# A change to a kernel

A Trainium2 kernel in Tile. Each change is traced through the code before it is run; then its result is given, and at the end why.

## The inputs

From the reference program:

~~~python
D_MODEL = 2048
BATCH = 1
SEQ = 256
DEPTH = 2
N_MIXERS = 3
N_HGRN_LAYERS = (DEPTH + N_MIXERS - 1) // N_MIXERS
DEEPNORM_ALPHA = (2 * DEPTH) ** 0.25
DEEPNORM_BETA = (8 * DEPTH) ** -0.25
LN_EPS = 1e-5
RMS_EPS = 1e-6
ROPE_THETA = 500000.0
ROPE_FRACTION = 4
HG_HEAD_DIM = 128
HG_HEADS = D_MODEL // HG_HEAD_DIM
HG_CHUNK = 64
NSA_HEAD_DIM = 128
NSA_HEADS = D_MODEL // NSA_HEAD_DIM
NSA_KV_GROUPS = 4
CMP_BLOCK = 32
CMP_STRIDE = 16
CMP_HIDDEN = 256
SLC_BLOCK = 64
SLC_TOPK = 16
NSA_WINDOW = 512
NSA_Q_BLOCK = 64
FORCE_BONUS = 1.0e4
SWA_HEAD_DIM = 64
SWA_HEADS = D_MODEL // SWA_HEAD_DIM
SWA_KV_HEADS = 4
SWA_WINDOW = 128
HG_IN = 4 * D_MODEL
NSA_IN = NSA_HEADS * NSA_HEAD_DIM + 6 * NSA_KV_GROUPS * NSA_HEAD_DIM + 3 * NSA_HEADS + D_MODEL
SWA_IN = SWA_HEADS * SWA_HEAD_DIM + 2 * SWA_KV_HEADS * SWA_HEAD_DIM + D_MODEL
kernel_name = "hybrid_hgrn2_nsa_swa_sink_deepnorm"
F32 = jnp.float32
_drawn_inputs = setup_inputs
def setup_inputs(seed: int = 0) -> dict:
    key = jax.random.key(seed)
    ks = iter(jax.random.split(key, 48))
    D = D_MODEL
    def dense(fan_in, fan_out, scale=1.0):
        return jax.random.normal(next(ks), (fan_in, fan_out), F32) * (fan_in ** -0.5) * scale
    def gain(n):
        return 1.0 + 0.02 * jax.random.normal(next(ks), (n,), F32)
    def small(shape):
        return 0.02 * jax.random.normal(next(ks), shape, F32)
    x = jax.random.normal(next(ks), (BATCH, SEQ, D), F32)
    positions = (jax.random.randint(next(ks), (BATCH, 1), 0, 4096, dtype=jnp.int32)
                 + jnp.arange(SEQ, dtype=jnp.int32)[None, :])
    hgrn_lb_logits = 0.5 * jax.random.normal(next(ks), (N_HGRN_LAYERS, D), F32)
    cmp_in = CMP_BLOCK * NSA_HEAD_DIM
    return {
        "x": x,
        "positions": positions,
        "hgrn_lb_logits": hgrn_lb_logits,
        "l0_w_in": dense(D, HG_IN),
        "l0_g_norm": gain(D),
        "l0_w_out": dense(D, D, DEEPNORM_BETA),
        "l0_ln_g": gain(D),
        "l0_ln_b": small((D,)),
        "l1_w_in": dense(D, NSA_IN),
        "l1_cmp_pos_k": small((CMP_BLOCK, NSA_HEAD_DIM)),
        "l1_cmp_w1_k": dense(cmp_in, CMP_HIDDEN),
        "l1_cmp_w2_k": dense(CMP_HIDDEN, NSA_HEAD_DIM),
        "l1_cmp_pos_v": small((CMP_BLOCK, NSA_HEAD_DIM)),
        "l1_cmp_w1_v": dense(cmp_in, CMP_HIDDEN),
        "l1_cmp_w2_v": dense(CMP_HIDDEN, NSA_HEAD_DIM),
        "l1_w_out": dense(D, D, DEEPNORM_BETA),
        "l1_ln_g": gain(D),
        "l1_ln_b": small((D,)),
        "l2_w_in": dense(D, SWA_IN),
        "l2_sinks": 0.5 * jax.random.normal(next(ks), (SWA_HEADS,), F32),
        "l2_w_out": dense(D, D, DEEPNORM_BETA),
        "l2_ln_g": gain(D),
        "l2_ln_b": small((D,)),
        "l3_w_in": dense(D, HG_IN),
        "l3_g_norm": gain(D),
        "l3_w_out": dense(D, D, DEEPNORM_BETA),
        "l3_ln_g": gain(D),
        "l3_ln_b": small((D,)),
    }
def setup_inputs(seed=0):
    import zlib
    import numpy as np
    out = dict(_drawn_inputs(seed))
    spreads = {}
    factors = {'l0_g_norm': 8.0,
     'l0_ln_g': 2.789,
     'l0_ln_b': 2.793,
     'l1_cmp_pos_k': 8.0,
     'l1_cmp_w1_k': 5.047,
     'l1_cmp_w2_k': 4.818,
     'l1_cmp_pos_v': 35.147,
     'l1_ln_g': 8.414,
     'l1_ln_b': 8.214}
    for name, (base, spread) in spreads.items():
        noise = np.random.default_rng([zlib.crc32(name.encode()), seed]).standard_normal(out[name].shape)
        drawn = base * np.exp(spread * noise) if base else spread * noise
        out[name] = __import__('jax').numpy.asarray(drawn.astype(out[name].dtype))
    for name, factor in factors.items():
        out[name] = (out[name] * factor).astype(out[name].dtype)
    return out
~~~

## The kernel

This version passes the check below.

~~~python
import math
from contextlib import ExitStack
import concourse.bass as bass
import concourse.tile as tile
from concourse import mybir
from concourse._compat import with_exitstack
F32 = mybir.dt.float32
F32R = mybir.dt.float32r
I32 = mybir.dt.int32
AF = mybir.ActivationFunctionType
OP = mybir.AluOpType
AX = mybir.AxisListType
PSUM = bass.MemoryType.PSUM
DRAM = bass.MemoryType.DRAM
D = 2048
S = 256
NT = S // 128
KT = D // 128
KG = KT // 4
DEPTH = 2
ALPHA = (2 * DEPTH) ** 0.25
LN_EPS = 1e-5
RMS_EPS = 1e-6
SCALE = 128.0 ** -0.5
NEG = -1.0e30
NB = S // 16 - 1
ORDER = list(range(7)) + list(range(14, 6, -1))
AHEAD = 300
WARM = 8
PT = 2
INV_FREQ = [1.0, 0.44036659598350525, 0.1939227432012558, 0.08539710193872452,
            0.03760603070259094, 0.016560440883040428, 0.007292664609849453,
            0.0032114461064338684, 0.0014142135623842478, 0.0006227724370546639,
            0.00027424818836152554, 0.00012076973507646471, 5.3182957344688475e-05,
            2.34199997066753e-05, 1.0313385246263351e-05, 4.541670477919979e-06]
TP1 = 6.28125
TP2 = 254.0 / 2 ** 17
TP3 = 2 * math.pi - TP1 - TP2
ROUND = 12582912.0
BLOCKS = list(range(16)) + list(range(31, 15, -1))
C_Q, C_KC, C_VC, C_KS, C_VS, C_KW, C_VW, C_G, C_Z = (
    0, 2048, 2560, 3072, 3584, 4096, 4608, 5120, 5168)
@with_exitstack
def trunk(ctx, tc, a, out):
    nc = tc.nc
    pe, act, dve, pool = nc.tensor, nc.scalar, nc.vector, nc.gpsimd
    x = a["x"].rearrange("o s d -> (o s) d")
    xt = a["xT"].rearrange("(k p) s -> p k s", p=128)
    y = out.rearrange("o s d -> (o s) d")
    consts = ctx.enter_context(tc.tile_pool(name="consts", bufs=1))
    acts = ctx.enter_context(tc.tile_pool(name="acts", bufs=4))
    wts = ctx.enter_context(tc.tile_pool(name="wts", bufs=5, side="right"))
    pj = ctx.enter_context(tc.tile_pool(name="pj", bufs=4, space=PSUM))
    mx = ctx.enter_context(tc.tile_pool(name="mx", bufs=4, space=PSUM))
    dram = ctx.enter_context(tc.tile_pool(name="dram", bufs=1, space=DRAM))
    norm0 = dram.tile([S, D], F32, name="norm0")
    def pjb(shape):
        return pj.tile(shape, F32, name="pjb", tag="pjb")
    def mxb(shape):
        return mx.tile(shape, F32, name="mxb", tag="mxb")
    def split(hi, lo, src):
        act.activation(hi, src, AF.Copy)
        dve.tensor_tensor(lo, src, hi.bitcast(F32), op=OP.subtract)
    ident = consts.tile([128, 128], F32, name="ident")
    pool.memset(ident, 1.0)
    pool.affine_select(ident, ident, pattern=[[-1, 128]], compare_op=OP.is_equal, fill=0.0,
                       base=0, channel_multiplier=1)
    class Pair:
        def __init__(self, name):
            self.hi = [acts.tile([128, 4, S], F32R, name=name + "h") for _ in range(KG)]
            self.lo = [acts.tile([128, 4, S], F32R, name=name + "l") for _ in range(KG)]
        def put(self, g, t, src):
            c = slice(128 * t, 128 * (t + 1))
            split(self.hi[g][:, :, c], self.lo[g][:, :, c], src)
        def at(self, k, c):
            return self.hi[k // 4][:, k % 4, c], self.lo[k // 4][:, k % 4, c]
    def load(w, j, c0, n):
        raw = slot([128, 2, n], F32, "wr", 3, 1)
        nc.sync.dma_start(raw, w[256 * j:256 * (j + 1), c0:c0 + n].rearrange("(k p) n -> p k n", p=128))
        return raw
    def weights(w, j, c0, n):
        return parts(load(w, j, c0, n))
    wide = ExitStack()
    extra = [None]
    turn = {}
    def widen():
        extra[0] = wide.enter_context(tc.tile_pool(name="wide", bufs=3, side="right"))
    def narrow():
        wide.close()
        extra[0] = None
    widen()
    def slot(shape, dtype, name, n, more):
        turn[name] = i = (turn.get(name, -1) + 1) % (n + more)
        p, b = (extra[0], more) if extra[0] and i >= n else (wts, n)
        return p.tile(shape, dtype, name=name, tag=name, bufs=b)
    def parts(raw):
        hi = slot(list(raw.shape), F32R, "wh", 5, 3)
        lo = slot(list(raw.shape), F32R, "wl", 5, 3)
        with tc.high_priority(AHEAD):
            split(hi, lo, raw)
        return hi, lo
    def tok_step(ps, xs, k, t, wh, wl):
        xh, xl = xs.at(k, slice(128 * t, 128 * (t + 1)))
        pe.matmul(ps, xh, wh, start=(k == 0), stop=False)
        pe.matmul(ps, xh, wl, start=False, stop=False)
        pe.matmul(ps, xl, wh, start=False, stop=(k == KT - 1))
    def project(xs, w, c0, also=None, n=512):
        ps = [pjb([128, n]) for _ in range(NT)]
        for j in range(KT // 2):
            hi, lo = weights(w, j, c0, n)
            for kk in range(2):
                for t in range(NT):
                    tok_step(ps[t], xs, 2 * j + kk, t, hi[:, kk], lo[:, kk])
            if also:
                also(j)
        return ps
    def project_by_tile(xs, w, c0, after):
        ps = [pjb([128, 512]) for _ in range(NT)]
        ws = [weights(w, j, c0, 512) for j in range(KT // 2)]
        for t in range(NT):
            for k in range(KT):
                hi, lo = ws[k // 2]
                tok_step(ps[t], xs, k, t, hi[:, k % 2], lo[:, k % 2])
            after(t, ps[t])
    def project_t(xs, w, c0, before=None):
        ps = [pjb([128, 2, S]) for _ in range(2)]
        for j in range(KT // 2):
            hi, lo = before(j) if before else weights(w, j, c0, 512)
            for kk in range(2):
                k = 2 * j + kk
                xh, xl = xs.at(k, slice(0, S))
                for b in range(4):
                    o = ps[b // 2][:, b % 2]
                    c = slice(128 * b, 128 * (b + 1))
                    pe.matmul(o, hi[:, kk, c], xh, start=(k == 0 and b % 2 == 0), stop=False,
                              skip_group_check=True)
                    pe.matmul(o, hi[:, kk, c], xl, start=False, stop=False, skip_group_check=True)
                    pe.matmul(o, lo[:, kk, c], xh, start=False, stop=(k == KT - 1),
                              skip_group_check=True)
        return ps
    def transposed(src):
        ps = mxb([128, 4, 128])
        for i in range(4):
            pe.transpose(ps[:, i], src[:, i], ident)
        return ps
    halves = consts.tile([128, 16], F32, name="halves")
    same = consts.tile([128, 128], I32, name="same")
    lvl = consts.tile([128, 4, NT, 64], I32, name="lvl")
    tri = consts.tile([128, NT, 128], F32, name="tri")
    cmask = consts.tile([128, NT, 16], F32, name="cmask")
    lb = consts.tile([128, KT], F32, name="lb")
    oml = consts.tile([128, KT], F32, name="oml")
    cc = consts.tile([128, NT, 32], F32, name="cc")
    ss = consts.tile([128, NT, 32], F32, name="ss")
    g0c = consts.tile([128, KT], F32, name="g0c")
    b0c = consts.tile([128, KT], F32, name="b0c")
    def rsqrt(o, v):
        pool.tensor_tensor(o, v, halves[:, :v.shape[1]], op=OP.pow)
    def columns(p, src):
        r = p.tile([KT, 128], F32, name="rows")
        nc.gpsimd.dma_start(r, src)
        ps = mxb([128, KT])
        pe.transpose(ps, r, ident[:KT, :KT])
        return ps
    def masks(p):
        pool.memset(halves, -0.5)
        vf = p.tile([128, 128], F32, name="vf")
        pool.memset(vf, 1.0)
        v = vf.rearrange("p (b j) -> p b j", j=8)
        pool.affine_select(v, v, pattern=[[-8, 16], [0, 8]], compare_op=OP.is_ge, fill=0.0,
                           base=0, channel_multiplier=1)
        pool.affine_select(v, v, pattern=[[8, 16], [1, 8]], compare_op=OP.is_ge, fill=0.0,
                           base=0, channel_multiplier=-1)
        dve.tensor_copy(same, vf)
        lvf = p.tile([128, 4, NT, 64], F32, name="lvf")
        pool.memset(lvf, 1.0)
        for i in range(4):
            m = 8 << i
            for t in range(NT):
                v = lvf[:, i, t].rearrange("p (b j) -> p b j", j=m)
                pool.affine_select(v, v, pattern=[[-2 * m, 64 // m], [0, m]], compare_op=OP.is_ge, fill=0.0,
                                   base=-m * t, channel_multiplier=1)
                pool.affine_select(v, v, pattern=[[2 * m, 64 // m], [0, m]], compare_op=OP.is_ge, fill=0.0,
                                   base=m - 1 + m * t, channel_multiplier=-1)
        dve.tensor_copy(lvl, lvf)
        lt = p.tile([128, 3, KT], F32, name="lt")
        dve.tensor_copy(lt[:, 0], columns(p, a["hgrn_lb_logits"].rearrange("l (h d) -> (l h) d", d=128)))
        dve.tensor_tensor(lt[:, 1], lt[:, 0], lt[:, 0], op=OP.subtract)
        act.activation(lt[:, 1], lt[:, 1], AF.Exp)
        dve.reciprocal(lt[:, 2], lt[:, 1])
        dve.tensor_tensor(lt[:, 2], lt[:, 1], lt[:, 2], op=OP.mult)
        dve.tensor_tensor(lb, lt[:, 2], lt[:, 2], op=OP.subtract)
        dve.tensor_scalar(oml, lb, -1.0, 1.0, op0=OP.mult, op1=OP.add)
    def tables(p):
        dve.tensor_copy(g0c, columns(p, a["l0_ln_g"].rearrange("(k d) -> k d", d=128)))
        dve.tensor_copy(b0c, columns(p, a["l0_ln_b"].rearrange("(k d) -> k d", d=128)))
        ti = p.tile([128, NT], I32, name="ti")
        pool.iota(ti, pattern=[[0, NT]], base=0, channel_multiplier=1)
        dve.tensor_scalar(ti[:, 1:2], ti[:, 1:2], 120, None, op0=OP.bitwise_xor)
        tp = p.tile([128, NT], F32, name="tp")
        dve.tensor_copy(tp, ti)
        dve.tensor_scalar(tp[:, 1:2], tp[:, 1:2], 128.0, None, op0=OP.add)
        tr = p.tile([128, NT, 128], I32, name="tr")
        pool.iota(tr[:, 0], pattern=[[1, 128]], base=0, channel_multiplier=0)
        pool.iota(tr[:, 1].rearrange("p (b j) -> p b j", j=8), pattern=[[-8, 16], [1, 8]], base=248,
                  channel_multiplier=0)
        trf = p.tile([128, NT, 128], F32, name="trf")
        dve.tensor_copy(trf, tr)
        last = p.tile([128, 16], F32, name="last")
        for i, n in enumerate(ORDER + [10 ** 6]):
            pool.memset(last[:, i:i + 1], 16.0 * n + 31.0)
        for t in range(NT):
            dve.tensor_scalar(tri[:, t], trf[:, t], tp[:, t:t + 1], NEG, op0=OP.is_gt, op1=OP.mult)
            dve.tensor_scalar(cmask[:, t], last, tp[:, t:t + 1], NEG, op0=OP.is_gt, op1=OP.mult)
        pi = p.tile([128, NT], I32, name="pi")
        nc.gpsimd.dma_start(pi, a["positions"].rearrange("o (t p) -> p (o t)", p=128))
        pf = p.tile([128, NT], F32, name="pf")
        dve.tensor_copy(pf, pi)
        fr = p.tile([128, 16], F32, name="fr")
        for i, f in enumerate(INV_FREQ):
            pool.memset(fr[:, i:i + 1], f)
        ang = p.tile([128, NT, 16], F32, name="ang")
        kr = p.tile([128, NT, 16], F32, name="kr")
        sn = p.tile([128, NT, 16], F32, name="sn")
        for t in range(NT):
            dve.tensor_scalar(ang[:, t], fr, pf[:, t:t + 1], None, op0=OP.mult)
        dve.tensor_scalar(kr, ang, 1.0 / (2 * math.pi), ROUND, op0=OP.mult, op1=OP.add)
        dve.tensor_scalar(kr, kr, ROUND, None, op0=OP.subtract)
        for c in (TP1, TP2, TP3):
            dve.scalar_tensor_tensor(ang, kr, -c, ang, op0=OP.mult, op1=OP.add)
        dve.tensor_scalar(ang, ang, 3.1415925, -3.1415925, op0=OP.min, op1=OP.max)
        act.activation(ss[:, :, 16:32], ang, AF.Sin)
        act.activation(sn, ang, AF.Sin, scale=0.5)
        dve.tensor_scalar(ss[:, :, 0:16], ss[:, :, 16:32], -1.0, None, op0=OP.mult)
        dve.tensor_tensor(sn, sn, sn, op=OP.mult)
        for c in (0, 16):
            dve.tensor_scalar(cc[:, :, c:c + 16], sn, -2.0, 1.0, op0=OP.mult, op1=OP.add)
    w0 = a["l0_w_in"]
    xT = Pair("a")
    with tc.tile_pool(name="start", bufs=4) as start:
        idle = start.tile([128, 128], F32, name="idle", bufs=1)
        dve.memset(idle, 0.0)
        ps = mxb([128, 128])
        for _ in range(WARM):
            pe.matmul(ps, idle, idle, start=True, stop=True)
        loaded = {}
        def fetch(j):
            xr = start.tile([128, 2, S], F32, name="xr")
            raw = slot([128, 2, 512], F32, "wr", 3, 1)
            for c in (slice(0, 1), slice(1, 2)) if j == 0 else (slice(0, 2),):
                nc.sync.dma_start(xr[:, c], xt[:, 2 * j:2 * j + 2][:, c])
                nc.sync.dma_start(raw[:, c], w0[256 * j:256 * (j + 1), D:D + 512].rearrange(
                    "(k p) n -> p k n", p=128)[:, c])
            loaded[j] = xr, raw
        def before(j):
            if j == 0:
                fetch(0)
                fetch(1)
            if j + 2 < KT // 2:
                fetch(j + 2)
            xr, raw = loaded.pop(j)
            hi, lo = slot([128, 2, 512], F32R, "wh", 5, 3), slot([128, 2, 512], F32R, "wl", 5, 3)
            xh, xl = (v[j // 2][:, 2 * (j % 2):2 * (j % 2) + 2] for v in (xT.hi, xT.lo))
            for c in (slice(0, 1), slice(1, 2)) if j == 0 else (slice(0, 2),):
                split(xh[:, c], xl[:, c], xr[:, c])
                split(hi[:, c], lo[:, c], raw[:, c])
            return hi, lo
        first = project_t(xT, w0, D, before=before)
    with tc.tile_pool(name="setup", bufs=1) as setup:
        masks(setup)
    oT = Pair("b")
    def recurrence(g, m0, ad, pf, pq):
        f = m0.tile([128, 4, S], F32, name="f")
        kf = m0.tile([128, 4, S], F32, name="kf")
        q0 = m0.tile([128, 4, S], F32, name="q0")
        qf = m0.tile([128, 4, S], F32, name="qf")
        for i in range(2):
            act.activation(f[:, 2 * i:2 * i + 2], pf[i], AF.Sigmoid)
            act.activation(kf[:, 2 * i:2 * i + 2], pf[i], AF.Sigmoid, scale=-1.0)
        for i in range(2):
            act.activation(q0[:, 2 * i:2 * i + 2], pq[i], AF.Copy)
        for h in range(4):
            n = 4 * g + h
            dve.tensor_scalar(f[:, h], f[:, h], oml[:, n:n + 1], lb[:, n:n + 1], op0=OP.mult, op1=OP.add)
            dve.tensor_scalar(kf[:, h], kf[:, h], oml[:, n:n + 1], None, op0=OP.mult)
        wd = m0.tile([128, 4, S], F32, name="wd")
        iw = m0.tile([128, 4, S], F32, name="iw")
        qd = m0.tile([128, 4, S], F32, name="qd")
        dve.tensor_scalar(qd, f, 2.0 ** -27, None, op0=OP.max)
        fb, wb, ib, qb = (v.rearrange("p h (b j) -> p (h b) j", j=8) for v in (qd, wd, iw, qd))
        kb, q0b = (v.rearrange("p h (b j) -> p (h b) j", j=8) for v in (kf, q0))
        pool.memset(wb[:, :, 3:4], 1.0)
        dve.tensor_copy(wb[:, :, 2:5:2], fb[:, :, 3:5])
        dve.tensor_tensor(wb[:, :, 1:6:4], wb[:, :, 2:5:2], fb[:, :, 2:6:3], op=OP.mult)
        dve.tensor_tensor(wb[:, :, 0:7:6], wb[:, :, 1:6:4], fb[:, :, 1:7:5], op=OP.mult)
        dve.tensor_tensor(wb[:, :, 7], wb[:, :, 6], fb[:, :, 7], op=OP.mult)
        dve.reciprocal(iw, wd)
        dve.tensor_tensor(qb[:, :, 0:4], q0b[:, :, 0:4], ib[:, :, 0:4], op=OP.mult)
        dve.tensor_tensor(qb[:, :, 4:8], q0b[:, :, 4:8], wb[:, :, 4:8], op=OP.mult)
        dve.tensor_tensor(wb[:, :, 0:4], kb[:, :, 0:4], wb[:, :, 0:4], op=OP.mult)
        dve.tensor_tensor(wb[:, :, 4:8], kb[:, :, 4:8], ib[:, :, 4:8], op=OP.mult)
        for t in range(NT):
            ps = mxb([128, 4, 128])
            for h in range(4):
                c = slice(128 * t, 128 * (t + 1))
                pe.matmul(ps[:, h], wd[:, h, c], qd[:, h, c], start=True, stop=True)
            dve.copy_predicated(ad[:, t], same[:, None, :].to_broadcast([128, 4, 128]), ps)
        dve.tensor_tensor(qf, q0, f, op=OP.mult)
        fm = f.rearrange("p h s -> p (h s)")
        for i in range(7):
            m = 1 << i
            n = 4 * S // (2 * m)
            fv = fm.rearrange("p (b r) -> p b r", r=2)
            if i < 3:
                qv = qf.rearrange("p h (b r j) -> p (h b) r j", r=2, j=m)
                kv = kf.rearrange("p h (b r j) -> p (h b) r j", r=2, j=m)
                dve.tensor_tensor(qv[:, :, 1], qv[:, :, 1], fv[:, :, 0, None].to_broadcast([128, n, m]),
                                  op=OP.mult)
                dve.tensor_tensor(kv[:, :, 0], kv[:, :, 0], fv[:, :, 1, None].to_broadcast([128, n, m]),
                                  op=OP.mult)
            else:
                nb = 64 // m
                qv = qf.rearrange("p h (t b r j) -> p h t b r j", t=NT, r=2, j=m)
                kv = kf.rearrange("p h (t b r j) -> p h t b r j", t=NT, r=2, j=m)
                ft = fm.rearrange("p (h t b r) -> p h t b r", h=4, t=NT, r=2)
                km = m0.tile([128, 4, nb, 2, m], F32, name="km", bufs=2)
                for t in range(NT):
                    act.activation(km[:, :, :, t], kv[:, :, t, :, t], AF.Copy)
                ps = mxb([128, 4, NT, nb, m])
                for h in range(4):
                    qh = qf[:, h]
                    later = bass.AP(tensor=qh.tensor, offset=qh.offset + m,
                                    ap=[qh.ap[0], [128 - m, NT], [2 * m, nb], [1, m]])
                    pe.matmul(ps[:, h], km[:, h].rearrange("p b r j -> p (b r j)"), later, start=True,
                              stop=True)
                for t in range(NT):
                    dve.copy_predicated(
                        ad[:, t].rearrange("p h (b r j) -> p h b r j", r=2, j=m)[:, :, :, 1 - t],
                        lvl[:, i - 3, t].rearrange("p (b j) -> p b j", j=m)[:, None].to_broadcast(
                            [128, 4, nb, m]), ps[:, :, t])
                    earlier = ft[:, :, t, :, t, None].to_broadcast([128, 4, nb, m])
                    later = ft[:, :, t, :, 1 - t, None].to_broadcast([128, 4, nb, m])
                    if i < 6 or t == 1:
                        dve.tensor_tensor(qv[:, :, t, :, 1 - t], qv[:, :, t, :, 1 - t], earlier, op=OP.mult)
                    if i < 6 or t == 0:
                        dve.tensor_tensor(kv[:, :, t, :, t], kv[:, :, t, :, t], later, op=OP.mult)
            if i < 6:
                fn = m0.tile([128, n], F32, name=f"f{i}")
                dve.tensor_tensor(fn, fv[:, :, 0], fv[:, :, 1], op=OP.mult)
                fm = fn
        ps = mxb([128, 4, 128])
        for h in range(4):
            pe.matmul(ps[:, h], kf[:, h, 0:128], qf[:, h, 128:256], start=True, stop=True)
        ao = m0.tile([128, 4, 128], F32, name="ao")
        act.activation(ao, ps, AF.Copy)
        return ao
    def gated(g, m0, ad, ao, v, gz):
        for t in range(NT):
            po = mxb([128, 4, 128])
            for h in range(4):
                c = slice(128 * h, 128 * (h + 1))
                if t:
                    pe.matmul(po[:, h], ao[:, h], v[:, 0, c], start=True, stop=False)
                pe.matmul(po[:, h], ad[:, t, h], v[:, t, c], start=not t, stop=True)
            sq = m0.tile([128, 4, 128], F32, name="sq")
            st = m0.tile([128, 3, 4], F32, name="st", bufs=2)
            act.activation(sq, po, AF.Square)
            dve.tensor_reduce(st[:, 0], sq, axis=AX.X, op=OP.add)
            dve.tensor_scalar(st[:, 1], st[:, 0], 1.0 / 128, RMS_EPS, op0=OP.mult, op1=OP.add)
            rsqrt(st[:, 2], st[:, 1])
            og = m0.tile([128, 4, 128], F32, name="og")
            for h in range(4):
                dve.scalar_tensor_tensor(og[:, h], po[:, h], st[:, 2, h:h + 1], gz[:, t, h], op0=OP.mult,
                                         op1=OP.mult)
            oT.put(g, t, transposed(og))
    with tc.tile_pool(name="m0", bufs=1) as m0:
        ad = m0.tile([128, NT, 4, 128], F32, name="ad")
        pool.memset(ad, 0.0)
        for g in range(4):
            c0 = 512 * g
            pf = project_t(xT, w0, D + c0) if g else first
            pq = project_t(xT, w0, c0)
            ao = recurrence(g, m0, ad, pf, pq)
            pv = project(xT, w0, 2 * D + c0)
            v = m0.tile([128, NT, 512], F32, name="v")
            for t in range(NT):
                act.activation(v[:, t], pv[t], AF.Copy)
            gn = m0.tile([128, 512], F32, name="gn")
            nc.gpsimd.dma_start(gn, a["l0_g_norm"][None, c0:c0 + 512].to_broadcast([128, 512]))
            pz = project(xT, w0, 3 * D + c0)
            gz = m0.tile([128, NT, 4, 128], F32, name="gz")
            for t in range(NT):
                z = gz[:, t].rearrange("p h d -> p (h d)")
                act.activation(z, pz[t], AF.Silu)
                pool.tensor_tensor(z, z, gn, op=OP.mult)
            gated(g, m0, ad, ao, v, gz)
    with tc.tile_pool(name="more", bufs=1) as more:
        tables(more)
    def moments(p, hb, stats, t):
        mv = p.tile([128, 4], F32, name="mv")
        dve.bn_aggr(mv[:, 0:2], stats[:, t])
        dve.tensor_scalar(mv[:, 2:3], mv[:, 1:2], LN_EPS, None, op0=OP.add)
        rsqrt(mv[:, 3:4], mv[:, 2:3])
        return mv
    hT = Pair("a")
    with tc.tile_pool(name="n0", bufs=2) as n0:
        hb = n0.tile([128, NT, D], F32, name="hb", bufs=1)
        stats = n0.tile([128, NT, 4, 6], F32, name="stats", bufs=1)
        for c in range(4):
            cs = slice(512 * c, 512 * (c + 1))
            xr = n0.tile([128, NT, 512], F32, name="xr")
            nc.gpsimd.dma_start(xr, x[:, cs].rearrange("(t p) d -> p t d", p=128))
            def residual(t, ps, c=c, cs=cs, xr=xr):
                dve.scalar_tensor_tensor(hb[:, t, cs], xr[:, t], ALPHA, ps, op0=OP.mult, op1=OP.add)
                dve.bn_stats(stats[:, t, c], hb[:, t, cs])
            def finish(t, ps):
                residual(t, ps)
                mv = moments(n0, hb, stats, t)
                for g in range(KG):
                    h = hb[:, t, 512 * g:512 * (g + 1)]
                    dve.tensor_scalar(h, h, mv[:, 0:1], mv[:, 3:4], op0=OP.subtract, op1=OP.mult)
                    ps = transposed(h.rearrange("p (k d) -> p k d", d=128))
                    h1 = n0.tile([128, 4, 128], F32, name="h1")
                    for k in range(4):
                        n = 4 * g + k
                        act.activation(h1[:, k], ps[:, k], AF.Identity, scale=g0c[:, n:n + 1],
                                       bias=b0c[:, n:n + 1])
                    hT.put(g, t, h1)
                nc.gpsimd.dma_start(norm0[128 * t:128 * (t + 1), :], hb[:, t])
            if c < 3:
                for t, ps in enumerate(project(oT, a["l0_w_out"], 512 * c)):
                    residual(t, ps)
            else:
                project_by_tile(oT, a["l0_w_out"], 512 * c, finish)
    w1 = a["l1_w_in"]
    oT = Pair("b")
    def split2(pair, at, src):
        split(pair[0][at], pair[1][at], src)
    def three(o, a, b, start, stop):
        pe.matmul(o, a[0], b[0], start=start, stop=False)
        pe.matmul(o, a[0], b[1], start=False, stop=False)
        pe.matmul(o, a[1], b[0], start=False, stop=stop)
    def rotary(p, t, ps):
        q = p.tile([128, 4, 128], F32, name="qr")
        act.activation(q, ps.rearrange("p (h d) -> p h d", d=128), AF.Copy)
        r = p.tile([128, 2, 4, 32], F32, name="rot", bufs=1)
        c = cc[:, t, None, :].to_broadcast([128, 4, 32])
        s = ss[:, t, None, :].to_broadcast([128, 4, 32])
        pool.tensor_tensor(r[:, 0], q[:, :, 0:32], c, op=OP.mult)
        pool.tensor_tensor(r[:, 1, :, 0:16], q[:, :, 16:32], s[:, :, 0:16], op=OP.mult)
        pool.tensor_tensor(r[:, 1, :, 16:32], q[:, :, 0:16], s[:, :, 16:32], op=OP.mult)
        pool.tensor_tensor(q[:, :, 0:32], r[:, 0], r[:, 1], op=OP.add)
        return q
    class Compression:
        def __init__(self, p, which):
            self.p, self.which = p, which
        def flatten(self, src):
            pos = self.p.tile([32, 128], F32, name="pos")
            nc.gpsimd.dma_start(pos, a["l1_cmp_pos_" + self.which])
            self.w2 = self.p.tile([128, 2, 128], F32, name="w2", bufs=2)
            nc.gpsimd.dma_start(self.w2, a["l1_cmp_w2_" + self.which].rearrange("(b p) n -> p b n", p=128))
            pp = mxb([128, 32])
            pe.transpose(pp, pos, ident[:32, :32])
            pT = self.p.tile([128, 32], F32, name="pT")
            dve.tensor_copy(pT, pp)
            self.hi = self.p.tile([128, 32, 4 * NB], F32R, name="flh", bufs=2)
            self.lo = self.p.tile([128, 32, 4 * NB], F32R, name="fll", bufs=2)
            c = src.rearrange("p g (c a j) -> p a j g c", a=2, j=8)
            for i in range(2):
                fl = self.p.tile([128, 16, 4, NB], F32, name="fl")
                for b0, n, c0 in (((0, 7, 0), (14, 1, 7), (7, 7, 9)), ((0, 7, 1), (7, 8, 8)))[i]:
                    for k in range(2):
                        o = fl[:, 8 * k:8 * k + 8, :, b0:b0 + n]
                        v = c[:, 1 - k if c0 > 7 else k, :, :, c0:c0 + n]
                        dve.tensor_tensor(o, v, pT[:, 16 * i + 8 * k:16 * i + 8 * k + 8, None, None]
                                          .to_broadcast([128, 8, 4, n]), op=OP.add)
                ls = slice(16 * i, 16 * i + 16)
                split(self.hi[:, ls], self.lo[:, ls], fl.rearrange("p l g n -> p l (g n)"))
        def step(self, i):
            if i == 0:
                self.ps = mxb([4 * NB, 256])
            raw = slot([128, 4, 256], F32, "wr", 3, 1)
            nc.sync.dma_start(raw, a["l1_cmp_w1_" + self.which][512 * i:512 * (i + 1), :].rearrange(
                "(l p) n -> p l n", p=128))
            wh, wl = parts(raw)
            for k in range(4):
                l = 4 * i + k
                pe.matmul(self.ps, self.hi[:, l], wh[:, k], start=(l == 0), stop=False)
                pe.matmul(self.ps, self.hi[:, l], wl[:, k], start=False, stop=False)
                pe.matmul(self.ps, self.lo[:, l], wh[:, k], start=False, stop=(l == 31))
        def hidden(self):
            h = self.p.tile([4 * NB, 256], F32, name="hid")
            act.activation(h, self.ps, AF.Silu)
            ps = mxb([128, 2, 4 * NB])
            for b in range(2):
                pe.transpose(ps[:, b], h[:, 128 * b:128 * (b + 1)], ident[:4 * NB, :4 * NB])
            hT = self.p.tile([128, 2, 4 * NB], F32, name="hidT")
            dve.tensor_copy(hT, ps)
            return hT
    def key_projection(c0, i, also=None):
        for t, ps in enumerate(project(hT, w1, c0, also)):
            o = 16 + 256 * t + 128 * i
            split2(keys, (slice(None), slice(None), slice(o, o + 128)), transposed(rotary(cp, t, ps)))
    def value_projection(c0, i, also=None):
        for t, ps in enumerate(project(hT, w1, c0, also)):
            split2(vals, (slice(None), t, i), ps)
    with tc.tile_pool(name="cmp", bufs=1) as cp:
        xk = cp.tile([128, 4, S], F32, name="xk")
        def key_tile(t, ps):
            act.activation(xk[:, :, 128 * t:128 * (t + 1)], transposed(rotary(cp, t, ps)), AF.Copy)
        project_by_tile(hT, w1, C_KC, key_tile)
        narrow()
        attention = ctx.enter_context(ExitStack())
        kv_pool = attention.enter_context(tc.tile_pool(name="kv", bufs=1, side="right"))
        keys = [kv_pool.tile([128, 4, 528], F32R, name=f"keys{i}") for i in range(2)]
        vals = [kv_pool.tile([128, NT, 2, 512], F32R, name=f"vals{i}") for i in range(2)]
        vcb = [kv_pool.tile([16, 512], F32R, name=f"vcb{i}") for i in range(2)]
        gates = kv_pool.tile([128, NT, 48], F32, name="gates")
        ck = Compression(cp, "k")
        ck.flatten(xk)
        xv = cp.tile([128, 4, S], F32, name="xv")
        for i, ps in enumerate(project_t(hT, w1, C_VC)):
            act.activation(xv[:, 2 * i:2 * i + 2], ps, AF.Copy)
        cv = Compression(cp, "v")
        cv.flatten(xv)
        key_projection(C_KS, 0, ck.step)
        h = ck.hidden()
        ps = mxb([128, 4, NB])
        for b in range(2):
            pe.matmul(ps, ck.w2[:, b], h[:, b].rearrange("p (g n) -> p g n", n=NB), start=(b == 0), stop=(b == 1))
        kb = cp.tile([128, 4, 16], F32, name="kb")
        pool.memset(kb, 0.0)
        act.activation(kb[:, :, 0:NB], ps, AF.Copy)
        split2(keys, (slice(None), slice(None), slice(0, 16)), kb)
        value_projection(C_VS, 0, cv.step)
        h = cv.hidden()
        ps = mxb([16, 4, 128])
        for n in range(4):
            for b in range(2):
                pe.matmul(ps[:NB, n], h[:, b, NB * n:NB * (n + 1)], cv.w2[:, b], start=(b == 0), stop=(b == 1))
        split2(vcb, slice(0, NB), ps[:NB].rearrange("p g d -> p (g d)"))
        key_projection(C_KW, 1)
        n = (512 + 48) // 2
        for t, ps in enumerate(project(hT, w1, C_VW, n=n)):
            split2(vals, (slice(None), t, 1, slice(0, n)), ps)
        for t, ps in enumerate(project(hT, w1, C_VW + n, n=n)):
            split2(vals, (slice(None), t, 1, slice(n, 512)), ps[:, 0:512 - n])
            act.activation(gates[:, t], ps[:, 512 - n:n], AF.Sigmoid)
    at = attention.enter_context(tc.tile_pool(name="at", bufs=2))
    def scores(g, t, q):
        qT = [at.tile([128, 4, 128], F32R, name=f"qT{i}") for i in range(2)]
        split2(qT, slice(None), transposed(q))
        n = t + 1
        ps = []
        for h0 in (0, 2):
            p = at.tile([128, 2, 16 + 256 * n], F32, name=f"p{t}")
            pw = p[:, :, 16:].rearrange("p h (j i s) -> p h j i s", i=2, s=128)
            ps.append((p, pw))
            for h in range(2):
                qh = [v[:, h0 + h] for v in qT]
                b = mxb([128, 16 + 256])
                three(b, qh, [v[:, g, 0:272] for v in keys], True, True)
                dve.tensor_tensor(p[:, h, 0:16], b[:, 0:16], cmask[:, t], op=OP.add)
                if t:
                    act.activation(p[:, h, 16:272], b[:, 16:272], AF.Copy)
                    b = mxb([128, 16 + 256])
                    three(b[:, 16:272], qh, [v[:, g, 272:528] for v in keys], True, True)
                dve.tensor_tensor(pw[:, h, t], b[:, 16:272].rearrange("p (i s) -> p i s", i=2),
                                  tri[:, t, None, :].to_broadcast([128, 2, 128]), op=OP.add)
            st = at.tile([128, 3, 3, 2], F32, name="st")
            top, total, fac = st[:, 0], st[:, 1], st[:, 2]
            dve.tensor_reduce(top[:, 0], p[:, :, 0:16], axis=AX.X, op=OP.max)
            for i in range(2):
                dve.tensor_reduce(top[:, 1 + i], pw[:, :, :, i], axis=AX.XY, op=OP.max)
            dve.tensor_scalar(top, top, -1.0e20, -SCALE, op0=OP.max, op1=OP.mult)
            for h in range(2):
                act.activation(p[:, h, 0:16], p[:, h, 0:16], AF.Exp, bias=top[:, 0, h:h + 1], scale=SCALE,
                               accum_out=total[:, 0, h:h + 1])
                for i in range(2):
                    act.activation(pw[:, h, :, i], pw[:, h, :, i], AF.Exp, bias=top[:, 1 + i, h:h + 1],
                                   scale=SCALE, accum_out=total[:, 1 + i, h:h + 1])
            dve.tensor_scalar(total, total, 1.0e-30, None, op0=OP.max)
            dve.reciprocal(fac, total)
            gs = gates[:, t].rearrange("p (i h) -> p i h", i=3)[:, :, 4 * g + h0:4 * g + h0 + 2]
            dve.tensor_tensor(fac, fac, gs, op=OP.mult)
            dve.tensor_tensor(p[:, :, 0:16], p[:, :, 0:16], fac[:, 0, :, None].to_broadcast([128, 2, 16]),
                              op=OP.mult)
            for i in range(2):
                for j in range(n):
                    dve.tensor_tensor(pw[:, :, j, i], pw[:, :, j, i],
                                      fac[:, 1 + i, :, None].to_broadcast([128, 2, 128]), op=OP.mult)
        return ps
    def values(g, t, ps):
        b = mxb([16, 4, 128])
        for h in range(4):
            pe.transpose(b[:, h], ps[h // 2][0][:, h % 2, 0:16], ident)
        pc = [at.tile([16, 4, 128], F32R, name=f"pc{i}", bufs=1) for i in range(2)]
        split2(pc, slice(None), b)
        pt = []
        for j in range(t + 1):
            for i in range(2):
                b = mxb([128, 4, 128])
                for h in range(4):
                    pe.transpose(b[:, h], ps[h // 2][1][:, h % 2, j, i], ident)
                o = [at.tile([128, 4, 128], F32R, name=f"pt{k}", bufs=PT) for k in range(2)]
                split2(o, slice(None), b)
                pt.append((j, i, o))
        c = slice(128 * g, 128 * (g + 1))
        po = mxb([128, 4, 128])
        three(po, [v[:NB, c] for v in vcb], [v[:NB] for v in pc], True, False)
        for j, i, o in pt:
            three(po, [v[:, j, i, c] for v in vals], o, False, (j, i) == (t, 1))
        o = at.tile([128, 4, 128], F32, name="o", bufs=4)
        act.activation(o, po, AF.Copy)
        return o
    def query(g):
        pq = project(hT, w1, C_Q + 512 * g)
        q = [rotary(at, t, pq[t]) for t in range(NT)]
        ps = [scores(g, t, q[t]) for t in range(NT)]
        return [values(g, t, ps[t]) for t in range(NT)]
    def gate(g, os):
        for i, ps in enumerate(project_t(hT, w1, C_Z + 512 * g)):
            zT = at.tile([128, 2, S], F32, name="zT", bufs=1)
            act.activation(zT, ps, AF.Silu)
            for t in range(NT):
                o = os[t][:, 2 * i:2 * i + 2]
                dve.tensor_tensor(o, o, zT[:, :, 128 * t:128 * (t + 1)], op=OP.mult)
        for t in range(NT):
            oT.put(g, t, os[t])
    gate(0, query(0))
    gate(1, query(1))
    os2, os3 = query(2), query(3)
    gate(2, os2)
    gate(3, os3)
    xs = []
    for c in range(4):
        cs = slice(512 * c, 512 * (c + 1))
        xr = acts.tile([128, NT, 512], F32, name="xr", tag="ah")
        nc.gpsimd.dma_start(xr, norm0[:, cs].rearrange("(t p) d -> p t d", p=128))
        gb = acts.tile([128, 2, 512], F32, name="gb", tag="al")
        for i, name in enumerate(("l0_ln_g", "l0_ln_b")):
            nc.gpsimd.dma_start(gb[:, i], a[name][None, cs].to_broadcast([128, 512]))
        for t in range(NT):
            pool.tensor_tensor(xr[:, t], xr[:, t], gb[:, 0], op=OP.mult)
            pool.tensor_tensor(xr[:, t], xr[:, t], gb[:, 1], op=OP.add)
        xs.append(xr)
    attention.close()
    n1 = ctx.enter_context(tc.tile_pool(name="n1", bufs=2))
    hb = n1.tile([128, NT, D], F32, name="hb", bufs=1)
    stats = n1.tile([128, NT, 4, 6], F32, name="stats", bufs=1)
    def row(name):
        r = n1.tile([128, D], F32, name=name, bufs=1)
        nc.sync.dma_start(r, a[name][None, :].to_broadcast([128, D]))
        return r
    for c in range(4):
        cs = slice(512 * c, 512 * (c + 1))
        def residual(t, ps, c=c, cs=cs, xr=xs[c]):
            dve.scalar_tensor_tensor(hb[:, t, cs], xr[:, t], ALPHA, ps, op0=OP.mult, op1=OP.add)
            dve.bn_stats(stats[:, t, c], hb[:, t, cs])
        def finish(t, ps):
            residual(t, ps)
            mv = moments(n1, hb, stats, t)
            with tc.manual_schedule(engines={mybir.EngineType.DVE}):
                for g in range(4):
                    gs = slice(512 * g, 512 * (g + 1))
                    h = hb[:, t, gs]
                    dve.scalar_tensor_tensor(h, h, mv[:, 0:1], g1[:, gs], op0=OP.subtract, op1=OP.mult)
                    dve.scalar_tensor_tensor(h, h, mv[:, 3:4], b1[:, gs], op0=OP.mult, op1=OP.add)
                    nc.sync.dma_start(y[128 * t:128 * (t + 1), gs], h)
        if c < 3:
            for t, ps in enumerate(project(oT, a["l1_w_out"], 512 * c)):
                residual(t, ps)
            if c == 1:
                widen()
                g1, b1 = row("l1_ln_g"), row("l1_ln_b")
        else:
            project_by_tile(oT, a["l1_w_out"], 512 * c, finish)
    wide.close()
_INS = ["x", "xT", "positions", "hgrn_lb_logits", "l0_w_in", "l0_g_norm", "l0_w_out", "l0_ln_g", "l0_ln_b",
        "l1_w_in", "l1_cmp_pos_k", "l1_cmp_w1_k", "l1_cmp_w2_k", "l1_cmp_pos_v", "l1_cmp_w1_v",
        "l1_cmp_w2_v", "l1_w_out", "l1_ln_g", "l1_ln_b"]
def kernel(**inputs):
    import numpy as np
    import concourse.bacc as bacc
    from concourse.bass_utils import run_bass_kernel_spmd
    def reorder(v, axis):
        shape = v.shape
        v = v.reshape(shape[:axis] + (S // 8, 8) + shape[axis + 1:])
        return np.take(v, BLOCKS, axis=axis).reshape(shape)
    nc = bacc.Bacc("TRN2", target_bir_lowering=False, num_devices=1)
    arrays, args = {}, {}
    for name in _INS:
        v = np.asarray(inputs["x" if name == "xT" else name])
        if name in ("x", "xT", "positions"):
            v = reorder(v, 1)
        v = np.ascontiguousarray(v[0].T if name == "xT" else v)
        arrays[f"in_{name}_dram"] = v
        args[name] = nc.dram_tensor(f"in_{name}_dram", v.shape, mybir.dt.from_np(v.dtype),
                                    kind="ExternalInput").ap()
    out = nc.dram_tensor("out_0_dram", (1, S, D), F32, kind="ExternalOutput").ap()
    with tile.TileContext(nc, schedule_with_timeline_sim=True) as tc:
        trunk(tc, args, out)
    r = run_bass_kernel_spmd(nc, [arrays], core_ids=[0])
    return reorder(np.asarray(r.results[0]["out_0_dram"]), 1)
~~~

## The check

Each version is built for the chip and then run in the instruction-level simulator with its race detector on. The run must end, and the outputs must be finite and agree with the reference within bounds. A version can fail by a data race, a semaphore race, a deadlock, NaN or inf, wrong values, a read of memory that it has not written, or a refusal by the build. The simulator fills memory that was never written with NaN and refuses most reads of bytes that still belong to an earlier tile. Tile gives a tile its slot at its first write; tiles of one tag take their slots in the order in which the code first writes them, while other ready work may be reordered; a deadlock over slots is found when the kernel is built.

## Change 1, to the kernel above

~~~diff
--- before.py
+++ after.py
@@ -443,7 +443,7 @@
     def rotary(p, t, ps):
         q = p.tile([128, 4, 128], F32, name="qr")
         act.activation(q, ps.rearrange("p (h d) -> p h d", d=128), AF.Copy)
-        r = p.tile([128, 2, 4, 32], F32, name="rot", bufs=1)
+        r = p.tile([128, 2, 4, 32], F32, name="rot", tag="rot", bufs=1)
         c = cc[:, t, None, :].to_broadcast([128, 4, 32])
         s = ss[:, t, None, :].to_broadcast([128, 4, 32])
         pool.tensor_tensor(r[:, 0], q[:, :, 0:32], c, op=OP.mult)
@@ -455,7 +455,7 @@
         def __init__(self, p, which):
             self.p, self.which = p, which
         def flatten(self, src):
-            pos = self.p.tile([32, 128], F32, name="pos")
+            pos = self.p.tile([32, 128], F32, name="pos", tag="pos")
             nc.gpsimd.dma_start(pos, a["l1_cmp_pos_" + self.which])
             self.w2 = self.p.tile([128, 2, 128], F32, name="w2", bufs=2)
             nc.gpsimd.dma_start(self.w2, a["l1_cmp_w2_" + self.which].rearrange("(b p) n -> p b n", p=128))
@@ -489,12 +489,12 @@
                 pe.matmul(self.ps, self.hi[:, l], wl[:, k], start=False, stop=False)
                 pe.matmul(self.ps, self.lo[:, l], wh[:, k], start=False, stop=(l == 31))
         def hidden(self):
-            h = self.p.tile([4 * NB, 256], F32, name="hid")
+            h = self.p.tile([4 * NB, 256], F32, name="hid", tag="rot")
             act.activation(h, self.ps, AF.Silu)
             ps = mxb([128, 2, 4 * NB])
             for b in range(2):
                 pe.transpose(ps[:, b], h[:, 128 * b:128 * (b + 1)], ident[:4 * NB, :4 * NB])
-            hT = self.p.tile([128, 2, 4 * NB], F32, name="hidT")
+            hT = self.p.tile([128, 2, 64], F32, name="hidT", tag="pos")[:, :, 0:4 * NB]
             dve.tensor_copy(hT, ps)
             return hT
     def key_projection(c0, i, also=None):
@@ -505,7 +505,7 @@
         for t, ps in enumerate(project(hT, w1, c0, also)):
             split2(vals, (slice(None), t, i), ps)
     with tc.tile_pool(name="cmp", bufs=1) as cp:
-        xk = cp.tile([128, 4, S], F32, name="xk")
+        xk = cp.tile([128, 4, S], F32, name="xk", tag="xk")
         def key_tile(t, ps):
             act.activation(xk[:, :, 128 * t:128 * (t + 1)], transposed(rotary(cp, t, ps)), AF.Copy)
         project_by_tile(hT, w1, C_KC, key_tile)
@@ -514,7 +514,10 @@
         kv_pool = attention.enter_context(tc.tile_pool(name="kv", bufs=1, side="right"))
         keys = [kv_pool.tile([128, 4, 528], F32R, name=f"keys{i}") for i in range(2)]
         vals = [kv_pool.tile([128, NT, 2, 512], F32R, name=f"vals{i}") for i in range(2)]
-        vcb = [kv_pool.tile([16, 512], F32R, name=f"vcb{i}") for i in range(2)]
+        vcb = [kv_pool.tile([128, 512], F32R, name=f"vcb{i}") for i in range(2)]
+        pcs = [kv_pool.tile([128, 2, 2, 64], F32R, name=f"pcs{i}") for i in range(NT)]
+        for v in pcs:
+            act.activation(v, ident[:, 0:1, None, None].to_broadcast([128, 2, 2, 64]), AF.Copy, scale=0.0)
         gates = kv_pool.tile([128, NT, 48], F32, name="gates")
         ck = Compression(cp, "k")
         ck.flatten(xk)
@@ -534,11 +537,23 @@
         split2(keys, (slice(None), slice(None), slice(0, 16)), kb)
         value_projection(C_VS, 0, cv.step)
         h = cv.hidden()
-        ps = mxb([16, 4, 128])
+        hs = cp.tile([128, 2, 4, 8, 16], F32, name="hs", tag="xk")
+        pool.memset(hs, 0.0)
+        for b in range(2):
+            dve.tensor_copy(hs[:, b, :, :, 0:NB], h[:, b].rearrange("p (g n) -> p g n", n=NB)[:, :, None, :]
+                            .to_broadcast([128, 4, 8, NB]))
+        ps = mxb([128, 4, 128])
         for n in range(4):
             for b in range(2):
-                pe.matmul(ps[:NB, n], h[:, b, NB * n:NB * (n + 1)], cv.w2[:, b], start=(b == 0), stop=(b == 1))
-        split2(vcb, slice(0, NB), ps[:NB].rearrange("p g d -> p (g d)"))
+                pe.matmul(ps[:, n], hs[:, b, n].rearrange("p r n -> p (r n)"), cv.w2[:, b],
+                          start=(b == 0), stop=(b == 1))
+        ps = ps.rearrange("p g d -> p (g d)")
+        for i in range(2):
+            r, o = (slice(64 * b, 64 * b + 64) for b in (i, 1 - i))
+            l = slice(64 * i + 32, 64 * i + 64)
+            act.activation(vcb[i][r], ps[r], AF.Copy)
+            dve.tensor_tensor(vcb[i][l], ps[l], vcb[i][l].bitcast(F32), op=OP.subtract)
+            act.activation(vcb[i][o], ident[o, 0:1].to_broadcast([64, 512]), AF.Copy, scale=0.0)
         key_projection(C_KW, 1)
         n = (512 + 48) // 2
         for t, ps in enumerate(project(hT, w1, C_VW, n=n)):
@@ -583,19 +598,23 @@
             dve.reciprocal(fac, total)
             gs = gates[:, t].rearrange("p (i h) -> p i h", i=3)[:, :, 4 * g + h0:4 * g + h0 + 2]
             dve.tensor_tensor(fac, fac, gs, op=OP.mult)
-            dve.tensor_tensor(p[:, :, 0:16], p[:, :, 0:16], fac[:, 0, :, None].to_broadcast([128, 2, 16]),
-                              op=OP.mult)
+            c = p[:, :, 0:16]
+            dve.tensor_tensor(c, c, fac[:, 0, :, None].to_broadcast([128, 2, 16]), op=OP.mult)
+            o = pcs[t][:, h0 // 2]
+            act.activation(o.rearrange("p h (j n) -> p h j n", n=32)[:, :, :, 0:16],
+                           c[:, :, None, :].to_broadcast([128, 2, 2, 16]), AF.Copy)
+            dve.tensor_tensor(o[:, :, 16:32], c, o[:, :, 0:16].bitcast(F32), op=OP.subtract)
             for i in range(2):
                 for j in range(n):
                     dve.tensor_tensor(pw[:, :, j, i], pw[:, :, j, i],
                                       fac[:, 1 + i, :, None].to_broadcast([128, 2, 128]), op=OP.mult)
         return ps
     def values(g, t, ps):
-        b = mxb([16, 4, 128])
-        for h in range(4):
-            pe.transpose(b[:, h], ps[h // 2][0][:, h % 2, 0:16], ident)
-        pc = [at.tile([16, 4, 128], F32R, name=f"pc{i}", bufs=1) for i in range(2)]
-        split2(pc, slice(None), b)
+        b = mxb([128, 2, 128])
+        for i in range(2):
+            pe.transpose(b[:, i], pcs[t][:, i].rearrange("p h n -> p (h n)").bitcast(F32), ident)
+        pc = at.tile([128, 2, 128], F32R, name="pc")
+        act.activation(pc, b, AF.Copy)
         pt = []
         for j in range(t + 1):
             for i in range(2):
@@ -607,9 +626,11 @@
                 pt.append((j, i, o))
         c = slice(128 * g, 128 * (g + 1))
         po = mxb([128, 4, 128])
-        three(po, [v[:NB, c] for v in vcb], [v[:NB] for v in pc], True, False)
-        for j, i, o in pt:
-            three(po, [v[:, j, i, c] for v in vals], o, False, (j, i) == (t, 1))
+        for n, (j, i, o) in enumerate(pt):
+            three(po, [v[:, j, i, c] for v in vals], o, n == 0, (j, i) == (t, 1))
+            for h in range(4) if n == 0 else ():
+                pe.matmul(po[:, h], vcb[h % 2][:, c], pc[:, h // 2], start=False, stop=False,
+                          skip_group_check=True)
         o = at.tile([128, 4, 128], F32, name="o", bufs=4)
         act.activation(o, po, AF.Copy)
         return o
@@ -661,11 +682,17 @@
             residual(t, ps)
             mv = moments(n1, hb, stats, t)
             with tc.manual_schedule(engines={mybir.EngineType.DVE}):
-                for g in range(4):
+                for g, half in ((0, 0), (0, 1), (1, 0), (1, 1), (2, 0), (2, 1), (3, 0), (3, 1)):
                     gs = slice(512 * g, 512 * (g + 1))
                     h = hb[:, t, gs]
-                    dve.scalar_tensor_tensor(h, h, mv[:, 0:1], g1[:, gs], op0=OP.subtract, op1=OP.mult)
-                    dve.scalar_tensor_tensor(h, h, mv[:, 3:4], b1[:, gs], op0=OP.mult, op1=OP.add)
+                    if half == 0:
+                        dve.scalar_tensor_tensor(h, h, mv[:, 0:1], g1[:, gs], op0=OP.subtract, op1=OP.mult)
+                        continue
+                    if g < 2:
+                        act.activation(h, h, AF.Copy, scale=mv[:, 3:4])
+                        pool.tensor_tensor(h, h, b1[:, gs], op=OP.add)
+                    else:
+                        dve.scalar_tensor_tensor(h, h, mv[:, 3:4], b1[:, gs], op0=OP.mult, op1=OP.add)
                     nc.sync.dma_start(y[128 * t:128 * (t + 1), gs], h)
         if c < 3:
             for t, ps in enumerate(project(oT, a["l1_w_out"], 512 * c)):
~~~

### Trace

1. The diff, in order.
 - `rot` and `pos` get explicit tags. `hid` moves to tag `rot`, and `hidT` becomes a [128,2,64] tile on tag `pos`, cut to 60 columns. `xk` gets tag `xk`.
 - `vcb` becomes [128,512]. New `pcs0`, `pcs1` are [128,2,2,64], zeroed by ScalarE.
 - `hs` on tag `xk` holds replicated hidden values. The value matmuls now fill 128 partitions, and `vcb` is written by halves.
 - `scores` writes hi/lo parts to `pcs[t]`.
 - `values` transposes `pcs` twice into one bank, copies to `pc`, and adds four matmuls into `po` after the first `three`.
 - The final norm puts the second operation of g<2 on ScalarE and GpSimd.

2. Tag `rot` in `cmp`, one slot. First writes in code order are: rotary for C_KC t=0,1, C_KS t=0,1, `hid`(k), `hid`(v), C_KW t=0,1. Each holder's last reader (the rotary add, or the two transposes of `h`) needs no later holder. `hid` is 256*4 = 1024 B, and `rot` is 2*4*32*4 = 1024 B. No cycle arises.

3. Tag `pos`, one slot: `pos`(k), `pos`(v), `hidT`(k), `hidT`(v). Both `pos` tiles are read by a transpose inside `flatten`, before any `hidden()`. `hidT`(k) is last read by the `ck.w2` matmuls before `cv.hidden()`. The copy writes columns 0:60 of each half, and readers take `h[:, b]` with 60 columns, so columns 60:64 are never read.

4. Tag `xk`: `hs` is 2*4*8*16*4 = 4096 B, the same as `xk`. `xk` is last read in `ck.flatten(xk)`, well before `hs`. The memset covers all of `hs`, then columns 0:15 of each 16 are overwritten for 8 repeats. The copy has three free dims, 4, 8, 15. Row 15 of each 16 stays zero.

5. Space in `cmp`, added in bytes.
 - consts: 512+64+512+2048+1024+128+64+64+256+256+64+64 = 5056.
 - acts: 16*4096 = 65536. wts: 13*4096 = 53248.
 - kv: keys 16896, vals 16384, vcb 4096, gates 384, pcs 2048 = 39808.
 - cmp: xk 4096, xv 4096, qr 2048, rot 1024, pos 512, w2 2048, pT 128, flh 15360, fll 15360, fl 3840, kb 256 = 48768.
 - Sum: 212416. The Trainium skill's SBUF page gives about 208 KiB usable, about 212,800 B, which leaves about 400 B. Every size is a multiple of 32. The margin is thin but positive; the old total was 544 B lower.

6. Space in `at`: 163648 is taken below it, leaving about 49,200. qr 4096, rot 1024, qT 8192, p0 4352, p1 8448, st at most 192, pc 2048, pt 8192, o 8192, zT 2048 make 46784. It fits.

7. Are all rows of `vcb` written? For i=0, r=0:64 gets hi, l=32:64 is overwritten by `ps - hi`, and o=64:128 gets zero. For i=1, r=64:128, l=96:128, o=0:64. Starts are 0, 32, 64, 96 with spans of 64 or 32. The subtract reads one PSUM and one SBUF operand and writes in place at equal addresses. `ps` has all 128 rows written by `hs` matmuls. Each column group n completes b=0,1 before the next starts, so a later start's bit clear harms no open sum. Everything is written and finite.

8. Does the packing compute the three products? Per head, `pcs` columns 0:16 and 32:48 hold p_hi, 16:32 hold p_lo, 48:64 stay zero from the first activation. `vcb` rows 0:32 hold v_hi twice and rows 32:64 v_lo twice. The dot product gives hi·hi, hi·lo, lo·hi and lo·0, exactly what `three` gave.
 The repeat index maps row 16r+n to block n, which matches. After the transpose, partition 64*(h%2)+n of `pc[:, h//2]` belongs to head h. h=0 takes `vcb[0]` with `pc[:,0]`, h=3 takes `vcb[1]` with `pc[:,1]`; the other head's half meets zeros. The values agree.

9. Could column 15 bring NaN? `kb` column 15 is zero and `cmask` adds NEG there, the top is clamped at -1e20, and exp gives 0. Being finite, it multiplies a zero row and adds nothing.

10. Reuse of `pcs[t]` across g: g+1's `scores` writes come after g's transposes in code, and Tile's access history orders them. Both halves h0=0,2 are written before `values`. The operand in the transpose is bitcast to F32 with F32 `ident` and F32 PSUM output, so types match. The parts were rounded at the write, and the copy to F32R repeats a rounding already done.

11. `po`: at n==0 the first matmul of `three` has start=True over all 512 columns, setting every bit. The four `po[:, h]` matmuls use start=False and `skip_group_check=True` and add 128 columns each. The last `three` stops at (0,1) for t=0 and (1,1) for t=1. No second start enters the bank, and PE keeps matmuls in order, as the PSUM page says.

12. Banks: `mxb` still gives one bank per tile out of four. The first `b` is released by one ScalarE copy; at t=1 the `b` tiles of the last two blocks wait for `pt` slots that `po`'s matmuls free, but they hold only two of the four banks, so `po` waits on nothing later than itself.

13. Final norm. DVE order per t is first(0), first(1), first(2), second(2), first(3), second(3). For g<2 ScalarE computes h*rstd and GpSimd adds `b1`, both in SBUF. The result is (h-mean)*g*rstd+b. The sync DMA follows in code and depends on the GpSimd write. Is a pointer scale legal with Copy? The ScalarE page allows scale as a [128,1] pointer for ACTIVATE, and bias stays at its default; the ScalarE activation tables page notes special operand handling for Copy without a refusal. A small doubt remains. The manual schedule names only DVE, whose instructions depend on nothing later in DVE order.

14. The names `r`, `o`, `l`, `v` at trunk level are not free variables of later helpers, which bind their own. `c` in `scores` is local.

15. Weighing: no certain fault was met. The riskiest new access is the full 128-row read of `vcb` and `pc`, closed by the zeroing activations of `pcs` and of `vcb[i][o]`. The margin of about 400 B and the Copy with pointer scale are the remaining doubts, both at the build. The forecast is a pass.

Verdict before the run: it passes the check (chance of passing: 83 in 100).

### Result

The version passed the check.

## Why change 1 passed

A near version failed with a data race:

~~~text
PsumBankConflict: PSUM bank conflict (core 0): PE WRITE(mxb_6846) and the earlier PE WRITE(mxb_6846) both use PSUM bank 4, partitions 0-31, and nothing orders them: the earlier instruction is PE instruction #4188 and engine PE is only synchronized with PE instructions through #4160. PSUM collision: two Tensor Engine matmuls from different row tiles (stationary operands at SBUF partitions 0 and 64, tiling mode 64x128) write the same PSUM bank quadrant (partitions 0-127 and 0-127) without ordering. The PE array runs different row tiles of one tiling mode concurrently; on trn2 this is NRT error 1004 (PSUM_COLLISION) at 4 or more fp32 columns per matmul and silently wrong sums at 1-2 columns.
[cut]
~~~

From that version to this one (the hunks that bear on the fault; 4 others are left out):

~~~diff
--- before.py
+++ after.py
@@ -515,5 +515,5 @@
         keys = [kv_pool.tile([128, 4, 528], F32R, name=f"keys{i}") for i in range(2)]
         vals = [kv_pool.tile([128, NT, 2, 512], F32R, name=f"vals{i}") for i in range(2)]
-        vcb = kv_pool.tile([128, 512], F32R, name="vcb")
+        vcb = [kv_pool.tile([128, 512], F32R, name=f"vcb{i}") for i in range(2)]
         pcs = [kv_pool.tile([128, 2, 2, 64], F32R, name=f"pcs{i}") for i in range(NT)]
         for v in pcs:
@@ -549,7 +549,10 @@
                           start=(b == 0), stop=(b == 1))
         ps = ps.rearrange("p g d -> p (g d)")
-        act.activation(vcb, ps, AF.Copy)
-        for r in (slice(32, 64), slice(96, 128)):
-            dve.tensor_tensor(vcb[r], ps[r], vcb[r].bitcast(F32), op=OP.subtract)
+        for i in range(2):
+            r, o = (slice(64 * b, 64 * b + 64) for b in (i, 1 - i))
+            l = slice(64 * i + 32, 64 * i + 64)
+            act.activation(vcb[i][r], ps[r], AF.Copy)
+            dve.tensor_tensor(vcb[i][l], ps[l], vcb[i][l].bitcast(F32), op=OP.subtract)
+            act.activation(vcb[i][o], ident[o, 0:1].to_broadcast([64, 512]), AF.Copy, scale=0.0)
         key_projection(C_KW, 1)
         n = (512 + 48) // 2
@@ -627,6 +630,6 @@
             three(po, [v[:, j, i, c] for v in vals], o, n == 0, (j, i) == (t, 1))
             for h in range(4) if n == 0 else ():
-                r = slice(64 * (h % 2), 64 * (h % 2) + 64)
-                pe.matmul(po[:, h], vcb[r, c], pc[r, h // 2], start=False, stop=False, skip_group_check=True)
+                pe.matmul(po[:, h], vcb[h % 2][:, c], pc[:, h // 2], start=False, stop=False,
+                          skip_group_check=True)
         o = at.tile([128, 4, 128], F32, name="o", bufs=4)
         act.activation(o, po, AF.Copy)
~~~

The riskiest place is the four compressed-value matmuls added into `po`. All four heads share one 2 KiB bank, and heads alternate between the two 64-row halves of the packed operands.

The passing version issues `pe.matmul(po[:, h], vcb[h % 2][:, c], pc[:, h // 2], ...)`. Both operands span all 128 partitions, so each matmul uses the whole array and no row tiles exist to run side by side. The unwanted head is removed by data: `vcb[0]` is zero in rows 64 to 127 and `vcb[1]` in rows 0 to 63, through `act.activation(vcb[i][o], ..., AF.Copy, scale=0.0)`. Those writes, with the zeroed `pcs`, also keep the full-row reads finite.

The near version used `r = slice(64 * (h % 2), 64 * (h % 2) + 64)` with `vcb[r, c]` and `pc[r, h // 2]`. Its message names stationary operands at partitions 0 and 64, tiling mode 64x128, and two unordered PE writes to one `mxb` tile. The pair is likely an even head and an odd head of one `po`; the message gives only the number of the earlier instruction, #4188.

The deciding rule stands in the message and in the PSUM page of the Trainium skill: different row tiles may not write one bank and quadrant at the same time. Writing different columns does not help. The message gives NRT error 1004 for this on trn2. Neither version has been run on a chip here.

The trace in hindsight. The forecast was right. Steps 7 and 8 carry most of the result: they show that every row of `vcb` is written and that the other head's half meets zeros.

The real hazard was not tested. Step 11 closes the shared bank with "PE keeps matmuls in order", which the PSUM page states, but that same page excepts row tiles. What protects `po` is the 128-row operand, which step 15 mentions only as a read needing initialised data.

Step 13 left the pointer scale on Copy open as a guess; build and simulator accept it. The result also settles the space doubt of steps 5 and 15: 212416 B against about 212,800 B, a margin of about 400 B, was accepted by the build.

To carry over. When small contractions are packed into partition halves and their results share a PSUM bank and quadrant, check the start partition and row count of each stationary operand: 64-row operands at 0 and 64 in one tiling mode are different row tiles and collide when nothing orders them, while zero-padded 128-row operands do not.
